# A change to a kernel

A Trainium2 kernel in Tile. Each change is traced through the code before it is run; then its result is given, and at the end why.

## The inputs

From the reference program:

~~~python
D_MODEL = 1024
BATCH = 1
SEQ = 256
DEPTH = 2
N_MIXERS = 2
HEAD_DIM = 64
N_HEADS = D_MODEL // HEAD_DIM
MIX_WIDTH = N_HEADS * HEAD_DIM
N_KV_A = max(1, N_HEADS // 8)
N_KV_B = max(1, N_HEADS // 4)
WINDOW = 128
MOBA_BLOCK = 256
MOBA_TOPK = 3
MOBA_Q_CHUNK = 16
ROPE_THETA = 10000.0
NORM_EPS = 1e-5
NEG = -1e30
N_LAYERS_A = (DEPTH + 1) // 2
N_LAYERS_B = DEPTH // 2
IN_A = 2 * MIX_WIDTH + 2 * N_KV_A * HEAD_DIM
IN_B = 2 * MIX_WIDTH + 2 * N_KV_B * HEAD_DIM
N_ATTN_HEADS = 8
N_KV_HEADS = 2
GQA_GROUP = N_ATTN_HEADS // N_KV_HEADS
ATTN_WIDTH = N_ATTN_HEADS * HEAD_DIM
KV_WIDTH = N_KV_HEADS * HEAD_DIM
ROPE_DIM = HEAD_DIM // 4
ROPE_THETA_2 = 500000.0
DILATED_PATTERNS = ((128, 1), (512, 4), (2048, 16))
ATTN_BLOCK = 128
SSM_HEAD_DIM = 64
SSM_HEADS = 16
SSM_INNER = SSM_HEADS * SSM_HEAD_DIM
SSM_GROUPS = 2
D_STATE = 128
CONV_WIDTH = 4
CHUNK = 128
CONV_CH = SSM_INNER + 2 * SSM_GROUPS * D_STATE
MIX_WIDTH_2 = ATTN_WIDTH + SSM_INNER
Q_END = ATTN_WIDTH
def setup_inputs(seed=0):
    out = dict(first_inputs(seed))
    for name, value in second_inputs(seed + 1).items():
        if name != "x":
            out[name + "_2"] = value
    return out
def setup_inputs(seed=0):
    import zlib
    import numpy as np
    out = dict(_drawn_inputs(seed))
    spreads = {}
    factors = {'norm_g': 4.859,
     'conv_b_2': 4.152,
     'ssm_norm_2': 2.849,
     'norm_ffn_2': 3.151,
     'final_norm_2': 2.86}
    for name, (base, spread) in spreads.items():
        noise = np.random.default_rng([zlib.crc32(name.encode()), seed]).standard_normal(out[name].shape)
        drawn = base * np.exp(spread * noise) if base else spread * noise
        out[name] = __import__('jax').numpy.asarray(drawn.astype(out[name].dtype))
    for name, factor in factors.items():
        out[name] = (out[name] * factor).astype(out[name].dtype)
    return out
~~~

## The kernel

This version passes the check below. Parts that the changes do not touch are left out, as marked.

~~~python
import math
from contextlib import ExitStack
import numpy as np
import concourse.bacc as bacc
import concourse.bass as bass
import concourse.tile as tile
from concourse import mybir
from concourse.bass_utils import run_bass_kernel_spmd
F32 = mybir.dt.float32
F32R = mybir.dt.float32r
I32 = mybir.dt.int32
AF = mybir.ActivationFunctionType
OP = mybir.AluOpType
P = 128
S = 256
D = 1024
KT = 8
EPS = 1e-5
BIG = 1e30
FFN = 2816
KF = FFN // P
HALF = float(np.float32(0.5))
V_NG = 0
V_FG = V_NG + 16
V_NM = V_FG + 8
V_NF = V_NM + 16
V_FN = V_NF + 16
V_SN = V_FN + 8
V_DS = V_SN + 16
V_CB = V_DS + 16
V_CW = V_CB + 24
V_SK = V_CW + 96
V_DB = V_SK + 16
V_AL = V_DB + 32
NV = V_AL + 32
C_ID = 0
C_L = C_ID + P
C_U = C_L + P
C_MA = C_U + P
C_MB = C_MA + 384
C_MD = C_MB + 384
C_T1 = C_MD + 384
C_IV = C_T1 + 4 * S
C_SG = C_IV + 1
NCST = C_SG + 1
TWO_PI = 2.0 * math.pi
MAGIC = 12582912.0
PHASES = ["a", "b", "m0", "f0", "m1", "f1", "end"]
class Engine:
    def __init__(self, build, name, real):
        self.build, self.ename, self.real = build, name, real
    def __getattr__(self, op):
        fn = getattr(self.real, op)
        if op == "dma_start":
            return fn
        def call(*args, **kw):
            self.build.account(self.ename, op, args, kw)
            return fn(*args, **kw)
        return call
class Engines:
    def __init__(self, build, nc):
        self.sync = nc.sync
        self.tensor = Engine(build, "PE", nc.tensor)
        self.vector = Engine(build, "DVE", nc.vector)
        self.scalar = Engine(build, "ACT", nc.scalar)
        self.gpsimd = Engine(build, "POOL", nc.gpsimd)
class Chain:
    def __init__(self, gen, ready):
        self.gen = gen
        self.ready = ready
        self.last = {}
class Timed(dict):
    def __init__(self, build):
        super().__init__()
        self.build = build
        self.at = {}
    def __setitem__(self, key, value):
        super().__setitem__(key, value)
        self.at[key] = self.build.cur.ready
class Build:
    LAG = 1
    LEAD = 60
    WMIN = 12
    SPARE = 10
    RAW = 3
    PAGES = 64
    LIMIT = 1e9
    URGENT = 4
    HOP = 100.0
    AHEAD = 700.0
    HEAD = 1500.0
    CALM = 1500.0
    SWAP = 600.0
    CAPS = dict(mm=5, sc=3, tr=3, pv=2)
    def __init__(self, ctx, tc, io):
        self.tc = tc
        self.nc = Engines(self, tc.nc)
        self.clk = dict(PE=0.0, DVE=0.0, ACT=0.0, POOL=0.0)
        self.cur = Chain(None, 0.0)
        self.cur.start = 0.0
        self.count = 0
        self.io = io
        self.n = 0
        self.phase = "i"
        def pool(name, bufs, **kw):
            return ctx.enter_context(tc.tile_pool(name=name, bufs=bufs, **kw))
        self.cp = pool("const", 1)
        self.wraw = pool("wraw", self.RAW)
        self.fp = pool("f", self.PAGES)
        self.xp = pool("x", 8)
        self.up = pool("u", 2)
        self.hp = pool("h", 6)
        self.sp = pool("s", 8)
        psum = dict(space=bass.MemoryType.PSUM)
        self.pp = pool("psum", 8, **psum)
        self.banks = [0.0] * 8
        self.used = dict(mm=0, sc=0, tr=0, pv=0)
        self.sides = []
        self.live = self.wlive = self.most = 0
        self.kept = {}
        self.x = Timed(self)
        self.res = Timed(self)
        self.plan = []
        self.dma_i = self.cast_i = self.cast_k = self.cast_slot = 0
        self.seg_i = self.seg_k = self.slot = 0
        self.dma_at = 1700.0
        self.units = {}
        self.bubbles = {}
    def name(self, s):
        self.n += 1
        return f"{self.phase}__{s}{self.n}"
    def f(self, shape=(P, 2, S), n="f"):
        self.live += 1
        self.most = max(self.most, self.live)
        return self.fp.tile(list(shape), F32, tag="f", name=self.name(n))
    def drop(self, n=1):
        self.live -= n
    def r(self, shape=(P, 2, S)):
        self.live += 1
        self.most = max(self.most, self.live)
        return self.fp.tile(list(shape), F32R, tag="f", name=self.name("r"))
    def xr(self, shape=(P, 2, S)):
        return self.xp.tile(list(shape), F32R, tag="x", name=self.name("x"))
    def small(self, n=2):
        return self.sp.tile([P, n], F32, tag=f"s{n}", name=self.name("s"), bufs=24)
    def bank(self, kind, shape):
        return self.pp.tile(list(shape), F32, tag="b", name=self.name("p"))
    def cost(self, eng, op, args, kw):
        out = kw.get("out", args[0] if args else None)
        aps = [x for x in list(args) + list(kw.values()) if hasattr(x, "shape")]
        n = 1
# ... lines 152 to 155 left out
        if eng == "PE":
# ... lines 157 to 161 left out
            if n < 128:
                return 110.0 * (2 if f32 else 1)
            return n / 2.4 * (4 if f32 else 1) * 1.02
        if eng == "ACT":
            acc = "accum_out" in kw
            return (52.0 if psum else 93.0) + 0.833 * n + 93.0 * cols
        if eng == "POOL":
            return 650.0
        if op in ("tensor_copy", "tensor_scalar") and not psum:
            return 68.0 + 0.52 * n + 93.0 * cols
        return (130.0 if psum else 68.0) + 1.042 * n + 93.0 * (cols if op != "tensor_tensor_reduce" else 0)
    def account(self, eng, op, args, kw):
        c = self.cur
        dep = max([c.start] + [t for e, t in c.last.items() if e != eng])
        start = max(self.clk[eng], dep)
        end = start + self.cost(eng, op, args, kw)
        self.clk[eng] = end
        self.count += 1
        c.last[eng] = end + self.HOP
        c.ready = max(c.ready, end + self.HOP)
    def go(self, gen):
        self.sides.append(Chain(gen, self.cur.ready))
    def until(self, cond):
        while not cond():
            yield "poll"
    def calm(self):
        while max(self.clk["DVE"], self.clk["ACT"]) > self.clk["PE"] + self.CALM:
            yield "poll"
    def bank_at(self, kind):
        if self.used[kind] >= self.CAPS[kind] or not self.banks:
            return None
        if kind == "mm" and self.used["mm"] >= 3 and len(self.banks) < 4:
            return None
        return min(self.banks)
    def grab(self, kind):
        self.banks.remove(min(self.banks))
        self.used[kind] += 1
    def take(self, kind):
        while self.bank_at(kind) is None or self.bank_at(kind) > self.clk["PE"]:
            yield "poll"
        self.grab(kind)
    def give(self, kind):
        self.banks.append(self.cur.ready)
        self.used[kind] -= 1
    def get(self, *keys):
        while not all(k in self.res for k in keys):
            yield "poll"
        self.cur.ready = max([self.cur.ready] + [self.res.at[k] for k in keys])
        if self.cur.ready > self.clk["PE"]:
            yield "wait"
    def step_sides(self):
        more = True
        nxt = []
        while more:
            more = False
            nxt = []
            for c in list(self.sides):
                if c.ready > self.clk["PE"]:
                    nxt.append(c.ready)
                    continue
                busy = max(self.clk["DVE"], self.clk["ACT"]) - self.LIMIT
                if busy > self.clk["PE"]:
# ... lines 224 to 236 left out
                self.cur = before
        return min(nxt) if nxt else None
    def seg(self, key, w, unit, k0, k1, kt, xkey, done, mode="T", last=None):
        for a in range(k0, k1, 8):
            self.plan.append(dict(key=key, w=w, unit=unit, k0=a, k1=min(a + 8, k1), kt=kt, xkey=xkey, done=done,
                                  mode=mode, phase=self.phase))
    def feed_dma(self, cut=1):
        s = self.plan[self.dma_i]
        before = self.cur
        n = s["k1"] - s["k0"]
        if "raw" not in s:
            s["raw"] = self.wraw.tile([P, n, S], F32, tag="raw", name=self.name("raw"))
            s["at"], s["parts"] = [], {}
        m = n // cut
        a = len(s["at"])
        self.cur = Chain(None, 0.0)
        if s["mode"] == "dt":
            self.load(s["raw"][:, :, 0:16], s["w"], 64 * n)
        else:
            self.load(s["raw"][:, a:a + m, :], s["w"][s["unit"], :, s["k0"] + a:s["k0"] + a + m, :], 1024 * m)
        s["at"] += [self.cur.ready] * m
        self.cur = before
        if len(s["at"]) < n:
            return
        self.dma_i += 1
    def feed(self):
        nc = self.nc
        while self.dma_i < len(self.plan) and self.dma_i - self.cast_i < self.RAW:
            self.feed_dma()
        while self.cast_i < self.dma_i and self.cast_slot < self.slot + self.LEAD:
# ... lines 267 to 270 left out
            s = self.plan[self.cast_i]
            k = s["k0"] + self.cast_k
            n = min(2, s["k1"] - k)
            c = 16 if s["mode"] == "dt" else S
            if self.wlive >= self.WMIN and self.wlive + self.live + self.SPARE > self.PAGES:
                return
            self.wlive += 2
            hi = self.fp.tile([P, n, c], F32R, tag="f", name=self.name("hi"))
            lo = self.fp.tile([P, n, c], F32R, tag="f", name=self.name("lo"))
            raw = s["raw"][:, self.cast_k:self.cast_k + n, 0:c]
            at = s["at"][self.cast_k + n - 1]
            self.cur = Chain(None, at)
            self.cur.start = at
            if self.clk["DVE"] + self.SWAP < self.clk["ACT"]:
                nc.vector.tensor_copy(hi, raw)
            else:
                nc.scalar.activation(hi, raw, AF.Copy)
            nc.vector.tensor_sub(lo, raw, hi.bitcast(F32))
            for i in range(n):
                s["parts"][k + i] = (hi[:, i, :], lo[:, i, :], self.cur.ready)
            self.cast_k += n
            self.cast_slot += n
            if s["k0"] + self.cast_k == s["k1"]:
                self.cast_i += 1
                self.cast_k = 0
    def slot_ready(self):
        s = self.plan[self.seg_i]
        k = s["k0"] + self.seg_k
        if (s["xkey"], k) not in self.x or k not in s.get("parts", ()):
            return None
        t = max(self.x.at[s["xkey"], k], s["parts"][k][2])
        if k == 0:
            b = self.bank_at("mm")
            if b is None:
                return None
            t = max(t, b)
        return t
    def emit_slot(self):
        nc = self.nc
        s = self.plan[self.seg_i]
        self.phase = s["phase"]
        k = s["k0"] + self.seg_k
        kt = s["kt"]
        hi, lo, at = s["parts"].pop(k)
        self.cur = Chain(None, at)
        self.cur.start = at
        xh, xl = self.x[s["xkey"], k]
        if k == 0:
            self.grab("mm")
            self.units[s["key"]] = self.bank("mm", (16, S) if s["mode"] == "dt" else (P, 2, S))
        ps = self.units[s["key"]]
        for m in range(1 if s["mode"] == "dt" else 2):
            c = slice(m * P, (m + 1) * P)
            if s["mode"] == "T":
                trio = ((hi[:, c], xh), (hi[:, c], xl), (lo[:, c], xh))
            elif s["mode"] == "dt":
                trio = ((hi, xh), (hi, xl), (lo, xh))
            else:
                trio = ((xh[:, c], hi), (xl[:, c], hi), (xh[:, c], lo))
            out = ps if s["mode"] == "dt" else ps[:, m, :]
            for i, (a, b) in enumerate(trio):
                nc.tensor.matmul(out, a, b, start=(k == 0 and m == 0 and i == 0), stop=(k == kt - 1 and i == 2),
                                 skip_group_check=True)
        self.seg_k += 1
        self.slot += 1
        if (k - s["k0"]) % 2 == 1 or k + 1 == s["k1"]:
            self.wlive -= 2
            if s["unit"] == 3 and s["xkey"] not in PHASES:
                self.drop(2)
        if s["k0"] + self.seg_k == s["k1"]:
            self.seg_i += 1
            self.seg_k = 0
# ... lines 343 to 362 left out
    def setup(self):
        nc, io = self.nc, self.io
        self.cst = self.cp.tile([P, NCST], F32, name="cst")
        self.vec = self.cp.tile([P, NV], F32, name="vec")
        self.ident = self.cst[:, C_ID:C_ID + P]
        self.t1 = self.cst[:, C_T1:C_T1 + 4 * S].rearrange("p (t s) -> p t s", s=S)
        self.ones = self.cp.tile([P, 2], F32, name="ones")
        nc.gpsimd.memset(self.ones, 1.0)
        self.mhalf = self.cp.tile([P, 2], F32, name="mhalf")
        nc.gpsimd.memset(self.mhalf, -0.5)
    def setup_late(self):
        nc = self.nc
        self.nsk = self.cp.tile([P, 16], F32, name="nsk")
        nc.vector.tensor_scalar(self.nsk, self.vec[:, V_SK:V_SK + 16], -1.0, None, op0=OP.mult)
        self.vec2 = self.cp.tile([P, 120], F32, name="vec2")
        nc.vector.tensor_scalar(self.vec2, self.vec[:, V_CB:V_CB + 120], HALF, None, op0=OP.mult)
        self.gfm = self.cp.tile([P, KT], F32, name="gfm")
        nc.vector.tensor_mul(self.gfm, self.vec[:, V_FG:V_FG + KT], self.vec[:, V_NM:V_NM + KT])
        self.ea = self.cp.tile([P, 32], F32, name="ea")
        nc.scalar.activation(self.ea, self.vec[:, V_AL:V_AL + 32], AF.Exp)
        self.t2 = self.cp.tile([P, 4, S], F32, name="t2")
        self.identr = self.cp.tile([P, P], F32R, name="identr")
        nc.scalar.activation(self.identr, self.ident, AF.Copy)
        self.negr = self.cp.tile([P, P], F32R, name="negr")
        nc.scalar.activation(self.negr, self.cst[:, C_L:C_L + P], AF.Copy, scale=-BIG)
        yield 1
    def v(self, off, i):
        return self.vec[:, off + i:off + i + 1]
    def rotary_tables(self):
        nc = self.nc
        yield from self.get(("k", "b"))
        posi = self.fp.tile([P, S], I32, tag="f", name="posi")
# ... lines 395 to 428 left out
    def split_scaled(self, h, off, u, key, g=None):
        nc = self.nc
        xh, xl = self.xr(), self.xr()
        g = self.vec if g is None else g
        gi = [g[:, off + 2 * u + i:off + 2 * u + i + 1] for i in range(2)]
        for i in range(2):
            nc.scalar.activation(xh[:, i, :], h[:, i, :], AF.Copy, scale=gi[i])
        yield 1
        for i in range(2):
            nc.vector.scalar_tensor_tensor(xl[:, i, :], h[:, i, :], gi[i], xh[:, i, :].bitcast(F32),
                                           op0=OP.mult, op1=OP.subtract)
            self.x[key, 2 * u + i] = (xh[:, i, :], xl[:, i, :])
    def columns(self, accs, ns):
# ... lines 442 to 479 left out
        return cols
    def rows(self, rc, key, half=True):
        nc = self.nc
        yield from self.take("tr")
# ... lines 484 to 495 left out
        if key in PHASES:
# ... lines 497 to 502 left out
    def keep(self, key, n=1):
        self.kept[key] = self.kept.get(key, 0) + n
    def norm(self, accs, key, n=D, half=True):
        cols = yield from self.columns(accs, n)
        yield 2
        if len(cols) == 2:
            yield from self.rows(cols[1], key)
            yield from self.rows(cols[0], (key, "first"), half=False)
            self.keep(key, 1)
        else:
            yield from self.rows(cols[0], key, half)
    def scaled(self, out, src, scale):
        act = self.cost("ACT", "activation", (out, src), dict(scale=scale))
        dve = self.cost("DVE", "tensor_scalar", (out, src), dict(scale=scale))
        if max(self.clk["ACT"], self.cur.ready) + act <= max(self.clk["DVE"], self.cur.ready) + dve:
            self.nc.scalar.activation(out, src, AF.Copy, scale=scale)
        else:
            self.nc.vector.tensor_scalar(out, src, scale, None, op0=OP.mult)
    def both(self, row):
        return row[:, None, :].to_broadcast([P, 2, S])
    def tables(self, base, row, key):
        nc = self.nc
        for i, n in ((1, "tk"), (0, "tq")):
            t = self.f(n=n)
            nc.vector.tensor_mul(t, base[:, 2 * i:2 * i + 2, :], self.both(row))
            self.res[n, key] = t
            self.keep(key)
            yield 1
    def rope(self, ps, nt, tab, mask, key, give=True):
        nc = self.nc
        rot, a = self.f((P, nt, S), n="rot"), self.f((P, nt, S), n="rope")
# ... lines 534 to 548 left out
    def v_tokens(self, ps, row, key):
# ... lines 550 to 563 left out
        self.res[key] = vk
    def kv_unit(self, key, base, mask):
        def done(ps):
            yield 1
            yield from self.get(("tk", key))
            row = self.res["row", key]
            yield from self.rope(ps[:, 0:1, :], 1, self.res["tk", key], mask, ("k", key), give=False)
            yield from self.v_tokens(ps[:, 1, :], row, ("v", key))
            self.give("mm")
        return done
    def q_unit(self, key, u, mask):
        def done(ps):
            yield 1
            yield from self.get(("tq", key))
            yield from self.rope(ps, 2, self.res["tq", key], mask, ("q", key, u))
        return done
    def gate_unit(self, key, u):
        def done(ps):
            nc = self.nc
            yield 1
            yield from self.get(("rowh", key))
            zh, t = self.f(n="zh"), self.f(n="gt")
            nc.vector.tensor_mul(zh, ps, self.both(self.res["rowh", key]))
            self.give("mm")
            yield self.LAG
            nc.scalar.activation(t, zh, AF.Tanh)
            yield self.LAG
            nc.vector.scalar_tensor_tensor(t, t, 1.0, zh, op0=OP.add, op1=OP.mult)
            self.drop()
            self.res["z", key, u] = t
        return done
    def head(self, q, k, rows, mask, sink, key, last):
        nc = self.nc
        yield from self.take("sc")
# ... lines 598 to 638 left out
        self.res["pt", key] = pt
    def attention(self, key, units, kname, vcols, mask, sinks, finish):
        nc = self.nc
        for u in range(units):
            yield from self.get(("q", key, u), ("k", key), ("v", key))
            q = self.res["q", key, u]
            for j in range(2):
                for hf in range(2):
                    rows = slice(64 * hf, 64 * hf + 64)
                    self.go(self.head(q[:, j, :], kname(u), rows, mask, None if sinks is None else sinks(u, j, hf),
                                      (key, u, j, hf), j == 1 and hf == 1))
                    self.cur.ready = max(self.cur.ready, self.clk["PE"]) + self.HEAD
                    yield "wait"
                    yield from self.calm()
                self.go(self.pv(key, u, j, vcols, finish))
    def pv(self, key, u, j, vcols, finish):
        nc = self.nc
        yield from self.get(*[("pt", (key, u, j, hf)) for hf in range(2)])
        if j == 0:
            yield from self.take("pv")
            self.res["po", key, u] = self.bank("pv", (P, 2, S))
        else:
            yield from self.get(("po", key, u))
        yield 1
# ... lines 663 to 670 left out
        if j == 1:
            yield 1
            yield from finish(u, po)
    def split(self, o, key, u):
        nc = self.nc
        oh, ol = self.r(), self.r()
        nc.scalar.activation(oh, o, AF.Copy)
        yield self.LAG
        nc.vector.tensor_sub(ol, o, oh.bitcast(F32))
        self.drop()
        for i in range(2):
            self.x[key, 2 * u + i] = (oh[:, i, :], ol[:, i, :])
    def gated_finish(self, key, okey):
        def finish(u, po):
            yield from self.get(("z", key, u))
            o = self.f(n="o")
            self.nc.vector.tensor_mul(o, po, self.res["z", key, u])
            self.drop()
            self.give("pv")
            yield self.LAG
            yield from self.split(o, okey, u)
        return finish
    def out_unit(self, key, u, hkey, hnext, scale, final=False):
        def done(ps):
            nc = self.nc
            yield 1
            yield from self.get(("h", hkey, u))
            hn = self.hp.tile([P, 2, S], F32, tag="h", name=self.name("h"))
            nc.vector.tensor_add(hn, ps, self.res["h", hkey, u])
            self.give("mm")
            self.res["h", hnext, u] = hn
            yield 1
            if scale is not None:
                self.go(self.split_scaled(hn, u=u, key=hnext, **scale(u)))
            self.go(self.squares(hn, hnext, u))
        return done
    def squares(self, h, key, u):
        nc = self.nc
        kinds = ("sq", "sg") if key == "m0" else ("sq",)
        sqs = []
        for kind in kinds:
            sq = self.f(n="sq")
            if kind == "sq":
                nc.scalar.activation(sq, h, AF.Square)
            else:
                for i in range(2):
                    nc.scalar.activation(sq[:, i, :], h[:, i, :], AF.Square, scale=self.v(V_FG, 2 * u + i))
            sqs.append(sq)
        yield 1
        for kind, sq in zip(kinds, sqs):
            if u:
                yield from self.get((kind, key, u - 1))
                nc.vector.tensor_add(sq, sq, self.res[kind, key, u - 1])
                self.drop()
            self.res[kind, key, u] = sq
        if u == 3:
            yield from self.norm([self.res[kind, key, 3] for kind in kinds], key)
    def plan_out(self, key, w, kt, cut, hkey, hnext, scale):
        for u in range(3):
            self.seg((key, u), w, u, 0, cut, kt, key, None)
        for u in range(3):
            self.seg((key, u), w, u, cut, kt, kt, key, self.out_unit(key, u, hkey, hnext, scale))
        self.seg((key, 3), w, 3, 0, kt, kt, key, self.out_unit(key, 3, hkey, hnext, scale))
    def plan_a(self):
        w = self.io["wa"]
        mask = [(i + 16) % 32 for i in range(32)]
        def unit(i, done, mode="T"):
            self.seg(("a", i), w, i, 0, KT, KT, "a", done, mode)
        unit(0, self.kv_unit("a", self.t1, mask))
        unit(1, self.q_unit("a", 0, mask))
        unit(2, self.q_unit("a", 1, mask))
        unit(5, self.gate_unit("a", 0))
        unit(3, self.q_unit("a", 2, mask))
        unit(6, self.gate_unit("a", 1))
        unit(4, self.q_unit("a", 3, mask))
        unit(7, self.gate_unit("a", 2))
        unit(8, self.gate_unit("a", 3))
        def side():
            yield from self.get(("row", "a"), "t1")
            yield from self.tables(self.t1, self.res["row", "a"], "a")
            yield from self.get(("v", "a"), ("k", "a"))
            k, v = self.res["k", "a"], self.res["v", "a"]
            yield from self.attention("a", 4, lambda u: k[:, 0, :], lambda u, b, hf: v[:, b, 64 * hf:64 * hf + 64],
                                      C_MA, lambda u, j, hf: 2 * u + j + 8 * hf, self.gated_finish("a", "ao"))
        self.go(side())
    def v_unit_tok(self, key):
        def done(ps):
            yield 1
            yield from self.get(("rc", key))
            rc = self.res["rc", key]
            vt = self.f(n="vt")
            for b in range(2):
                self.nc.scalar.activation(vt[:, b, :], ps[:, b, :], AF.Copy, scale=rc[:, b:b + 1])
            self.give("mm")
            self.keep(key)
            self.res["v", key] = vt
        return done
    def k_unit(self, key, mask):
        def done(ps):
            yield 1
            yield from self.get(("tk", key))
            yield from self.rope(ps, 2, self.res["tk", key], mask, ("k", key))
        return done
    def plan_b(self):
        w = self.io["wb"]
        mask = [(i + 16) % 32 for i in range(32)]
        def unit(i, done, mode="T"):
            self.seg(("b", i), w, i, 0, KT, KT, "b", done, mode)
        unit(0, self.k_unit("b", mask))
        unit(1, self.v_unit_tok("b"), "tok")
        unit(2, self.q_unit("b", 0, mask))
        unit(3, self.q_unit("b", 1, mask))
        unit(6, self.gate_unit("b", 0))
        unit(4, self.q_unit("b", 2, mask))
        unit(7, self.gate_unit("b", 1))
        unit(5, self.q_unit("b", 3, mask))
        unit(8, self.gate_unit("b", 2))
        unit(9, self.gate_unit("b", 3))
        def side():
            yield from self.get(("row", "b"))
            yield from self.tables(self.t1, self.res["row", "b"], "b")
            yield from self.get(("v", "b"), ("k", "b"))
            k, v = self.res["k", "b"], self.res["v", "b"]
            def vcols(u, b, hf):
                g = 2 * (u // 2) + hf
                return v[:, b, 64 * g:64 * g + 64]
            yield from self.attention("b", 4, lambda u: k[:, u // 2, :], vcols, C_MB, None,
                                      self.gated_finish("b", "bo"))
        self.go(side())
    def conv_unit(self, l, t0, key):
        def done(ps):
            nc = self.nc
            mk = f"m{l}"
            yield 1
            yield from self.get(("row", mk))
            up = self.up.tile([P, 2, S + 4], F32, tag="u", name=self.name("u"))
            nc.gpsimd.memset(up[:, :, 0:3], 0.0)
            nc.vector.tensor_mul(up[:, :, 3:3 + S], ps, self.both(self.res["row", mk]))
            self.give("mm")
            yield self.LAG
            acc = self.f(n="acc")
            def wc(i, j):
                o = 24 + (l * 12 + t0 + i) * 4 + j
                return self.vec2[:, o:o + 1]
            for i in range(2):
                b = self.vec2[:, l * 12 + t0 + i:l * 12 + t0 + i + 1]
                nc.scalar.activation(acc[:, i, :], up[:, i, 3:3 + S], AF.Identity, bias=b, scale=wc(i, 3))
            yield self.LAG
            for j in range(3):
                for i in range(2):
                    nc.vector.scalar_tensor_tensor(acc[:, i, :], up[:, i, j:j + S], wc(i, j), acc[:, i, :],
                                                   op0=OP.mult, op1=OP.add)
                yield 1
            t = self.f(n="xs")
            yield 1
            nc.scalar.activation(t, acc, AF.Tanh)
            yield self.LAG
            nc.vector.scalar_tensor_tensor(t, t, 1.0, acc, op0=OP.add, op1=OP.mult)
            self.drop()
            if key[0] != "xs":
                self.keep(mk)
            self.res[key] = t
        return done
    def t3(self):
        return self.sp.tile([P, 2, 16], F32, tag="t32", name=self.name("t"), bufs=12)
    def dt_unit(self, l):
        def done(ps):
            nc = self.nc
            mk = f"m{l}"
            yield 1
            dT = self.sp.tile([16, S], F32, tag="dT", name=self.name("dT"), bufs=1)
# ... lines 842 to 848 left out
            yield 1
            yield from self.get(("rc", mk))
            rc = self.res["rc", mk]
            d = self.t3()
            bias = self.vec[:, V_DB + 16 * l:V_DB + 16 * l + 16]
# ... lines 854 to 875 left out
            yield 1
            dt, a = self.t3(), self.t3()
            nc.vector.scalar_tensor_tensor(dt, d, 0.0, s, op0=OP.max, op1=OP.add)
            yield 1
            for b in range(2):
                nc.vector.scalar_tensor_tensor(a[:, b, :], dt[:, b, :], -1.0, self.ea[:, 16 * l:16 * l + 16],
                                               op0=OP.mult, op1=OP.mult)
            self.res["dt", l] = dt
            yield 1
            yield from self.take("tr")
# ... lines 886 to 892 left out
            bias = self.sp.tile([P, 3, 16], F32, tag="bias", name=self.name("bias"), bufs=2)
# ... lines 894 to 896 left out
            self.res["a", l] = (a, bias)
        return done
    def cb_chain(self, l):
        nc = self.nc
        yield from self.get(("B", l), ("C", l))
        bt, ct = self.res["B", l], self.res["C", l]
        for key, r, c in (("cb0", slice(0, P), slice(0, S)), ("cb1", slice(P, S), slice(P, S))):
# ... lines 904 to 914 left out
    def decay(self, l, u, c):
# ... lines 916 to 928 left out
        if c == 1:
            yield 1
            m = self.f((P, 4, P), n="m")
            for h in range(4):
                nc.scalar.activation(m[:, h, :], ps[:, h, :], AF.Exp, bias=bias[:, 2, 4 * u + h:4 * u + h + 1])
            ms.append((m, ("cb0", l), slice(P, S), 2))
            yield 1
        nc.tensor.matmul(ps, self.identr, self.negr[:, None, :].to_broadcast([P, 4, P]), start=False, stop=True,
                         skip_group_check=True)
        yield 1
        m = self.f((P, 4, P), n="m")
        for h in range(4):
            nc.scalar.activation(m[:, h, :], ps[:, h, :], AF.Exp, bias=bias[:, c, 4 * u + h:4 * u + h + 1])
        ms.append((m, (f"cb{c}", l), slice(0, P), c))
        self.give("sc")
        for m, k, cols, i in ms:
# ... lines 945 to 948 left out
    def state_inputs(self, l, u):
        nc = self.nc
        yield from self.get(("xs", l, u), ("dt", l))
        xu, dt = self.res["xs", l, u], self.res["dt", l]
        yield 1
        yield from self.take("tr")
# ... lines 955 to 960 left out
        for c in range(2):
            nc.vector.tensor_mul(g[:, c, :, :], tr[:, c, :, :].rearrange("p i (h d) -> p (i h) d", d=64),
                                 dt[:, c, 4 * u:4 * u + 4].unsqueeze(2).to_broadcast([P, 4, 64]))
        self.give("tr")
        self.res["xg", l, u] = g
# ... lines 966 to 968 left out
    def scan_out(self, l, u):
        nc = self.nc
        mk, ok = f"m{l}", f"mo{l}"
        yield from self.get(*[("m", l, u, i) for i in range(3)], ("xg", l, u))
        xg = self.res["xg", l, u]
# ... lines 974 to 977 left out
        for j in range(2):
            for part in range(3):
                for h in (2 * j, 2 * j + 1):
                    o = po[64 * (h % 2):64 * (h % 2) + 64, j, :]
                    args = ((o[:, 0:P], xg[:, 0, h, :], ms[0][:, h, :], True, True),
                            (o[:, P:S], xg[:, 0, h, :], ms[2][:, h, :], True, False),
                            (o[:, P:S], xg[:, 1, h, :], ms[1][:, h, :], False, True))[part]
                    nc.tensor.matmul(*args[:3], start=args[3], stop=args[4], skip_group_check=True)
            if j == 0:
# ... lines 987 to 992 left out
        self.give("pv")
        yield from self.get(("z", mk, u))
        yield 1
        nc.vector.tensor_mul(y, y, self.res["z", mk, u])
        self.drop()
        yield self.LAG
# ... lines 999 to 1003 left out
        yield self.LAG
        yield from self.get(("y", l, u - 1))
        nc.vector.tensor_add(sq, sq, self.res["y", l, u - 1][1])
        self.drop()
        yield from self.norm([sq], ("g", l, u // 2), 512, half=False)
        rw = self.res["row", ("g", l, u // 2)]
        for v in (u - 1, u):
            yield 1
            y = self.res["y", l, v][0]
            for i in range(2):
                nc.vector.scalar_tensor_tensor(y[:, i, :], y[:, i, :], self.v(V_SN, 8 * l + 2 * v + i), rw,
                                               op0=OP.mult, op1=OP.mult)
            self.go(self.split(y, ok, 2 + v))
        self.drop(self.kept.pop(("g", l, u // 2)))
    def plan_m(self, l):
        w = self.io["w2"][l]
        mk, ok = f"m{l}", f"mo{l}"
        mask = [i + 8 if i < 8 else (i - 8 if i < 16 else i) for i in range(32)]
        def unit(i, done):
            self.seg((mk, i), w, i, 0, KT, KT, mk, done)
        unit(0, self.kv_unit(mk, None, mask))
        unit(1, self.q_unit(mk, 0, mask))
        unit(2, self.q_unit(mk, 1, mask))
        self.seg((mk, "dt"), self.io["wdt"][l], 0, 0, KT, KT, mk, self.dt_unit(l), "dt")
        unit(3, self.conv_unit(l, 8, ("B", l)))
        unit(4, self.conv_unit(l, 10, ("C", l)))
        unit(5, self.conv_unit(l, 0, ("xs", l, 0)))
        unit(6, self.conv_unit(l, 2, ("xs", l, 1)))
        unit(9, self.gate_unit(mk, 0))
        unit(7, self.conv_unit(l, 4, ("xs", l, 2)))
        unit(10, self.gate_unit(mk, 1))
        unit(8, self.conv_unit(l, 6, ("xs", l, 3)))
        unit(11, self.gate_unit(mk, 2))
        unit(12, self.gate_unit(mk, 3))
        def finish(u, po):
            o = self.f(n="o")
            self.nc.scalar.activation(o, po, AF.Copy)
            self.give("pv")
            yield self.LAG
            yield from self.split(o, ok, u)
        def side():
            if l == 0:
                yield from self.get("t2")
            yield from self.get(("row", mk))
            yield from self.tables(self.t2, self.res["row", mk], mk)
            yield from self.get(("v", mk), ("k", mk))
            k, v = self.res["k", mk], self.res["v", mk]
            yield from self.attention(mk, 2, lambda u: k[:, 0, :], lambda u, b, hf: v[:, b, 64 * hf:64 * hf + 64],
                                      C_MD, None, finish)
        def residual():
            yield from self.get(("row", (mk, "first")), *[("h", mk, u) for u in range(4)])
            rf = self.res["row", (mk, "first")]
            for u in range(4):
                t = self.hp.tile([P, 2, S], F32, tag="h", name=self.name("h"))
                for i in range(2):
                    self.nc.vector.scalar_tensor_tensor(t[:, i, :], self.res["h", mk, u][:, i, :],
                                                        self.v(V_FG, 2 * u + i), rf, op0=OP.mult, op1=OP.mult)
                    yield 2
                self.res["h", "m0x", u] = t
        self.go(side())
        self.go(self.cb_chain(l))
        if l == 0:
            self.go(residual())
        for u in range(4):
            for c in range(2):
                self.go(self.decay(l, u, c))
            self.go(self.state_inputs(l, u))
            self.go(self.scan_out(l, u))
    def up_unit(self, l, u):
        def done(ps):
            nc = self.nc
            fk, ok = f"f{l}", f"fo{l}"
            yield 1
            yield from self.get(("row", fk))
            t = self.f(n="up")
            nc.vector.tensor_mul(t, ps, self.both(self.res["row", fk]))
            self.give("mm")
            yield 1
            yield from self.get(("z", fk, u))
            nc.vector.tensor_mul(t, t, self.res["z", fk, u])
            self.drop()
            yield self.LAG
            yield from self.split(t, ok, u)
        return done
    def plan_f(self, l):
        fk = f"f{l}"
        for u in range(KF // 2):
            self.seg((fk, "g", u), self.io["wg"][l], u, 0, KT, KT, fk, self.gate_unit(fk, u))
            self.seg((fk, "u", u), self.io["wu"][l], u, 0, KT, KT, fk, self.up_unit(l, u))
    def final(self):
        nc = self.nc
        yield from self.get(("row", "end"))
        row = self.res["row", "end"]
        for u in range(4):
            t = self.f(n="fin")
            for i in range(2):
                nc.vector.scalar_tensor_tensor(t[:, i, :], self.res["h", "end", u][:, i, :],
                                               self.v(V_FN, 2 * u + i), row, op0=OP.mult, op1=OP.mult)
            nc.sync.dma_start(out=self.io["out"][:, 2 * u:2 * u + 2, :], in_=t)
    def load(self, out, src, n):
        self.nc.sync.dma_start(out=out, in_=src)
        self.dma_at = max(self.dma_at, self.clk["PE"] + 1600.0) + 0.355 * n + 30.0
        self.cur.ready = max(self.cur.ready, self.dma_at + 900.0)
    def load_x(self, u):
        t = self.hp.tile([P, 2, S], F32, tag="h", name=self.name("h"))
        self.load(t, self.io["x"][:, 2 * u:2 * u + 2, :], 2048)
        self.res["h", "a", u] = t
    def first_loads(self):
        c = self.cst
        self.load(self.vec, self.io["vec"], 4 * NV)
        for u in range(4):
            self.load_x(u)
            self.feed_dma(4)
        self.load(c[:, 0:C_MA], self.io["cst"][:, 0:C_MA], 4 * C_MA)
        self.res["consts"] = True
        self.feed_dma()
        self.load(c[:, C_T1:NCST], self.io["cst"][:, C_T1:NCST], 4 * (NCST - C_T1))
        self.load(c[:, C_MA:C_MA + 384], self.io["cst"][:, C_MA:C_MA + 384], 4 * 384)
        self.res["t1"] = True
        self.feed_dma()
        for x in (C_MB, C_MD):
            self.load(c[:, x:x + 384], self.io["cst"][:, x:x + 384], 4 * 384)
        self.cur.ready = 0.0
    def start(self):
        for u in range(4):
            yield from self.get(("h", "a", u))
            self.go(self.split_scaled(self.res["h", "a", u], V_NG, u, "a"))
        for u in range(4):
            yield "wait"
            self.go(self.squares(self.res["h", "a", u], "a", u))
        yield from self.get("consts")
        yield from self.setup_late()
    def run(self):
        nc, io = self.nc, self.io
        self.setup()
        self.go(self.start())
        self.phase = "a"
        self.plan_a()
        self.phase = "ao"
        self.plan_out("ao", io["wo"][0], KT, 6, "a", "b", lambda u: dict(off=V_NG + KT))
        self.go(self.rotary_tables())
        self.phase = "b"
        self.plan_b()
        self.phase = "bo"
        self.plan_out("bo", io["wo"][1], KT, 6, "b", "m0", lambda u: dict(off=0, g=self.gfm))
        for l in range(2):
            self.phase = f"m{l}"
            self.plan_m(l)
            self.phase = f"mo{l}"
            self.plan_out(f"mo{l}", io["wo2"][l], 12, 8, "m0x" if l == 0 else "m1", f"f{l}",
                          lambda u, l=l: dict(off=V_NF + KT * l))
            self.phase = f"f{l}"
            self.plan_f(l)
            self.phase = f"fo{l}"
            nxt = "m1" if l == 0 else "end"
            for u in range(4):
                self.seg((f"fo{l}", u), io["wd"][l], u, 0, KF, KF, f"fo{l}",
                         self.out_unit(f"fo{l}", u, f"f{l}", nxt,
                                       (lambda u: dict(off=V_NM + KT)) if l == 0 else None))
        self.go(self.final())
        self.first_loads()
        self.run_plan()
def _units(w, cols):
    k = w.shape[0]
    t = w[:, cols].reshape(k // P, P, -1, 256)
    return np.ascontiguousarray(t.transpose(2, 1, 0, 3))
def _feat(v):
    return v.reshape(-1, P).T
# ... lines 1172 to 1198 left out
HEAD_PERM = list(range(0, 16)) + list(range(32, 48)) + list(range(16, 32)) + list(range(48, 64))
def _head_cols(base, heads, perm=None):
    perm = list(range(64)) if perm is None else perm
    return [base + 64 * h + d for h in heads for d in perm]
def _pack(a):
# ... lines 1204 to 1211 left out
              + list(range(768, 1792)))
    every = list(range(D))
    io = {}
    io["x"] = np.ascontiguousarray(a["x"][0].T.reshape(KT, P, S).transpose(1, 0, 2))
    io["wa"] = _units(a["w_in_a"][0], cols_a)
    io["wb"] = _units(a["w_in_b"][0], cols_b)
    io["wo"] = np.stack([_units(a["w_out"][0][_head_cols(0, pa)], every),
                         _units(a["w_out"][1][_head_cols(0, pb)], every)])
    io["w2"] = np.stack([_units(a["w_in_2"][l], cols_2) for l in range(2)])
    io["wdt"] = np.stack([np.ascontiguousarray(a["w_in_2"][l][:, 3328:3344].reshape(KT, P, 16).transpose(1, 0, 2))
                          for l in range(2)])
    rows = _head_cols(0, pd) + list(range(512, 1536))
    io["wo2"] = np.stack([_units(a["w_out_2"][l][rows], every) for l in range(2)])
    ff = list(range(FFN))
    io["wg"] = np.stack([_units(a["w_gate_2"][l], ff) for l in range(2)])
    io["wu"] = np.stack([_units(a["w_up_2"][l], ff) for l in range(2)])
    io["wd"] = np.stack([_units(a["w_down_2"][l], every) for l in range(2)])
    vec = np.empty((P, NV), np.float32)
    vec[:, V_NG:V_NG + 16] = _feat(a["norm_g"])
    vec[:, V_FG:V_FG + 8] = _feat(a["final_g"])
    vec[:, V_NM:V_NM + 16] = _feat(a["norm_mix_2"])
    vec[:, V_NF:V_NF + 16] = _feat(a["norm_ffn_2"])
    vec[:, V_FN:V_FN + 8] = _feat(a["final_norm_2"])
    vec[:, V_SN:V_SN + 16] = _feat(a["ssm_norm_2"])
    vec[:, V_DS:V_DS + 16] = _feat(np.repeat(a["d_skip_2"], 64, axis=1))
# ... lines 1237 to 1245 left out
def build(tc, io):
    with ExitStack() as ctx:
        ctx.enter_context(tc.manual_schedule())
        b = Build(ctx, tc, io)
        b.run()
        return b
def kernel(**inputs):
    a = {k: np.asarray(v) for k, v in inputs.items()}
    arrays = _pack(a)
    nc = bacc.Bacc("TRN2", target_bir_lowering=False, num_devices=1)
    io = {k: nc.dram_tensor(k, v.shape, mybir.dt.from_np(v.dtype), kind="ExternalInput").ap()
          for k, v in arrays.items()}
    io["out"] = nc.dram_tensor("out", (P, KT, S), F32, kind="ExternalOutput").ap()
    with tile.TileContext(nc) as tc:
        build(tc, io)
    r = run_bass_kernel_spmd(nc, [arrays], core_ids=[0])
    o = r.results[0]["out"]
    return np.ascontiguousarray(o.transpose(1, 0, 2).reshape(1, D, S).transpose(0, 2, 1))
~~~

## The check

Each version is built for the chip and then run in the instruction-level simulator with its race detector on. The run must end, and the outputs must be finite and agree with the reference within bounds. A version can fail by a data race, a semaphore race, a deadlock, NaN or inf, wrong values, a read of memory that it has not written, or a refusal by the build. The simulator fills memory that was never written with NaN and refuses most reads of bytes that still belong to an earlier tile. Tile gives a tile its slot at its first write; tiles of one tag take their slots in the order in which the code first writes them, while other ready work may be reordered; a deadlock over slots is found when the kernel is built.

## Change 1, to the kernel above

~~~diff
--- before.py
+++ after.py
@@ -89,8 +89,12 @@
     HOP = 100.0
     AHEAD = 700.0
     HEAD = 1500.0
-    CALM = 1500.0
-    SWAP = 600.0
+    CALM = 2500.0
+    ORDER_M = "kv q0 q1 dt B C x0 x1 z0 x2 z1 x3 z2 z3"
+    ATT_LAST = False
+    CUT_M = 8
+    CUT_IN = 6
+    SWAP = 300.0
     CAPS = dict(mm=5, sc=3, tr=3, pv=2)
     def __init__(self, ctx, tc, io):
         self.tc = tc
@@ -116,6 +120,7 @@
         self.banks = [0.0] * 8
         self.used = dict(mm=0, sc=0, tr=0, pv=0)
         self.sides = []
+        self.ups = 0
         self.live = self.wlive = self.most = 0
         self.kept = {}
         self.x = Timed(self)
@@ -251,7 +256,7 @@
         a = len(s["at"])
         self.cur = Chain(None, 0.0)
         if s["mode"] == "dt":
-            self.load(s["raw"][:, :, 0:16], s["w"], 64 * n)
+            self.load(s["raw"][:, :, 0:16], s["w"][:, s["k0"]:s["k1"], :], 64 * n)
         else:
             self.load(s["raw"][:, a:a + m, :], s["w"][s["unit"], :, s["k0"] + a:s["k0"] + a + m, :], 1024 * m)
         s["at"] += [self.cur.ready] * m
@@ -731,11 +736,25 @@
         for u in range(3):
             self.seg((key, u), w, u, cut, kt, kt, key, self.out_unit(key, u, hkey, hnext, scale))
         self.seg((key, 3), w, 3, 0, kt, kt, key, self.out_unit(key, 3, hkey, hnext, scale))
+    def plan_in(self, lst):
+        c = self.CUT_IN
+        for n, (key, w, i, xkey, done, mode) in enumerate(lst):
+            if n == 0:
+                self.seg(key, w, i, 0, c, KT, xkey, None, mode)
+                continue
+            if n == 1:
+                self.seg(key, w, i, 0, c, KT, xkey, None, mode)
+                p = lst[0]
+                self.seg(p[0], p[1], p[2], c, KT, KT, p[3], p[4], p[5])
+                self.seg(key, w, i, c, KT, KT, xkey, done, mode)
+                continue
+            self.seg(key, w, i, 0, KT, KT, xkey, done, mode)
     def plan_a(self):
         w = self.io["wa"]
         mask = [(i + 16) % 32 for i in range(32)]
+        lst = []
         def unit(i, done, mode="T"):
-            self.seg(("a", i), w, i, 0, KT, KT, "a", done, mode)
+            lst.append((("a", i), w, i, "a", done, mode))
         unit(0, self.kv_unit("a", self.t1, mask))
         unit(1, self.q_unit("a", 0, mask))
         unit(2, self.q_unit("a", 1, mask))
@@ -745,6 +764,8 @@
         unit(4, self.q_unit("a", 3, mask))
         unit(7, self.gate_unit("a", 2))
         unit(8, self.gate_unit("a", 3))
+        for key, w, i, xkey, done, mode in lst:
+            self.seg(key, w, i, 0, KT, KT, xkey, done, mode)
         def side():
             yield from self.get(("row", "a"), "t1")
             yield from self.tables(self.t1, self.res["row", "a"], "a")
@@ -774,8 +795,9 @@
     def plan_b(self):
         w = self.io["wb"]
         mask = [(i + 16) % 32 for i in range(32)]
+        lst = []
         def unit(i, done, mode="T"):
-            self.seg(("b", i), w, i, 0, KT, KT, "b", done, mode)
+            lst.append((("b", i), w, i, "b", done, mode))
         unit(0, self.k_unit("b", mask))
         unit(1, self.v_unit_tok("b"), "tok")
         unit(2, self.q_unit("b", 0, mask))
@@ -786,6 +808,7 @@
         unit(5, self.q_unit("b", 3, mask))
         unit(8, self.gate_unit("b", 2))
         unit(9, self.gate_unit("b", 3))
+        self.plan_in(lst)
         def side():
             yield from self.get(("row", "b"))
             yield from self.tables(self.t1, self.res["row", "b"], "b")
@@ -803,6 +826,8 @@
             mk = f"m{l}"
             yield 1
             yield from self.get(("row", mk))
+            yield from self.until(lambda: self.ups < 2)
+            self.ups += 1
             up = self.up.tile([P, 2, S + 4], F32, tag="u", name=self.name("u"))
             nc.gpsimd.memset(up[:, :, 0:3], 0.0)
             nc.vector.tensor_mul(up[:, :, 3:3 + S], ps, self.both(self.res["row", mk]))
@@ -820,7 +845,10 @@
                 for i in range(2):
                     nc.vector.scalar_tensor_tensor(acc[:, i, :], up[:, i, j:j + S], wc(i, j), acc[:, i, :],
                                                    op0=OP.mult, op1=OP.add)
-                yield 1
+                if j < 2:
+                    yield 1
+            self.ups -= 1
+            yield 1
             t = self.f(n="xs")
             yield 1
             nc.scalar.activation(t, acc, AF.Tanh)
@@ -1013,34 +1041,32 @@
             for i in range(2):
                 nc.vector.scalar_tensor_tensor(y[:, i, :], y[:, i, :], self.v(V_SN, 8 * l + 2 * v + i), rw,
                                                op0=OP.mult, op1=OP.mult)
-            self.go(self.split(y, ok, 2 + v))
+            self.go(self.split(y, ok, v + (0 if self.ATT_LAST else 2)))
         self.drop(self.kept.pop(("g", l, u // 2)))
     def plan_m(self, l):
         w = self.io["w2"][l]
         mk, ok = f"m{l}", f"mo{l}"
         mask = [i + 8 if i < 8 else (i - 8 if i < 16 else i) for i in range(32)]
-        def unit(i, done):
-            self.seg((mk, i), w, i, 0, KT, KT, mk, done)
-        unit(0, self.kv_unit(mk, None, mask))
-        unit(1, self.q_unit(mk, 0, mask))
-        unit(2, self.q_unit(mk, 1, mask))
-        self.seg((mk, "dt"), self.io["wdt"][l], 0, 0, KT, KT, mk, self.dt_unit(l), "dt")
-        unit(3, self.conv_unit(l, 8, ("B", l)))
-        unit(4, self.conv_unit(l, 10, ("C", l)))
-        unit(5, self.conv_unit(l, 0, ("xs", l, 0)))
-        unit(6, self.conv_unit(l, 2, ("xs", l, 1)))
-        unit(9, self.gate_unit(mk, 0))
-        unit(7, self.conv_unit(l, 4, ("xs", l, 2)))
-        unit(10, self.gate_unit(mk, 1))
-        unit(8, self.conv_unit(l, 6, ("xs", l, 3)))
-        unit(11, self.gate_unit(mk, 2))
-        unit(12, self.gate_unit(mk, 3))
+        units = {"kv": (0, self.kv_unit(mk, None, mask)), "q0": (1, self.q_unit(mk, 0, mask)),
+                 "q1": (2, self.q_unit(mk, 1, mask)), "B": (3, self.conv_unit(l, 8, ("B", l))),
+                 "C": (4, self.conv_unit(l, 10, ("C", l)))}
+        for u in range(4):
+            units[f"x{u}"] = (5 + u, self.conv_unit(l, 2 * u, ("xs", l, u)))
+            units[f"z{u}"] = (9 + u, self.gate_unit(mk, u))
+        lst = []
+        for name in self.ORDER_M.split():
+            if name == "dt":
+                lst.append(((mk, "dt"), self.io["wdt"][l], 0, mk, self.dt_unit(l), "dt"))
+            else:
+                i, done = units[name]
+                lst.append(((mk, i), w, i, mk, done, "T"))
+        self.plan_in(lst)
         def finish(u, po):
             o = self.f(n="o")
             self.nc.scalar.activation(o, po, AF.Copy)
             self.give("pv")
             yield self.LAG
-            yield from self.split(o, ok, u)
+            yield from self.split(o, ok, u + (4 if self.ATT_LAST else 0))
         def side():
             if l == 0:
                 yield from self.get("t2")
@@ -1087,9 +1113,11 @@
         return done
     def plan_f(self, l):
         fk = f"f{l}"
+        lst = []
         for u in range(KF // 2):
-            self.seg((fk, "g", u), self.io["wg"][l], u, 0, KT, KT, fk, self.gate_unit(fk, u))
-            self.seg((fk, "u", u), self.io["wu"][l], u, 0, KT, KT, fk, self.up_unit(l, u))
+            lst.append(((fk, "g", u), self.io["wg"][l], u, fk, self.gate_unit(fk, u), "T"))
+            lst.append(((fk, "u", u), self.io["wu"][l], u, fk, self.up_unit(l, u), "T"))
+        self.plan_in(lst)
     def final(self):
         nc = self.nc
         yield from self.get(("row", "end"))
@@ -1150,7 +1178,7 @@
             self.phase = f"m{l}"
             self.plan_m(l)
             self.phase = f"mo{l}"
-            self.plan_out(f"mo{l}", io["wo2"][l], 12, 8, "m0x" if l == 0 else "m1", f"f{l}",
+            self.plan_out(f"mo{l}", io["wo2"][l], 12, self.CUT_M, "m0x" if l == 0 else "m1", f"f{l}",
                           lambda u, l=l: dict(off=V_NF + KT * l))
             self.phase = f"f{l}"
             self.plan_f(l)
@@ -1221,6 +1249,8 @@
     io["wdt"] = np.stack([np.ascontiguousarray(a["w_in_2"][l][:, 3328:3344].reshape(KT, P, 16).transpose(1, 0, 2))
                           for l in range(2)])
     rows = _head_cols(0, pd) + list(range(512, 1536))
+    if Build.ATT_LAST:
+        rows = rows[512:] + rows[:512]
     io["wo2"] = np.stack([_units(a["w_out_2"][l][rows], every) for l in range(2)])
     ff = list(range(FFN))
     io["wg"] = np.stack([_units(a["w_gate_2"][l], ff) for l in range(2)])
~~~

### Trace

1. Hunks in order.
- Constants: `CALM` 1500→2500 and `SWAP` 600→300 steer only the emission model. `ORDER_M`, `ATT_LAST = False`, `CUT_M = 8` and `CUT_IN = 6` are new.
- `self.ups = 0` is a new build-time counter.
- `feed_dma`: the "dt" source becomes `s["w"][:, k0:k1, :]`.
- `plan_in`: the first two units of a list are cut into k 0..5 and k 6..7 and interleaved. This touches tag "raw" shapes, "hi"/"lo" in tag "f", PSUM tag "b" and `used["mm"]`.
- `plan_a`: units are collected, then emitted by a `for key, w, i, xkey, done, mode` loop.
- `plan_b`: goes through `plan_in`.
- `conv_unit`: `ups` gates the tag "u" tile (bufs 2), and one yield moves.
- `scan_out` and `finish`: the split index depends on `ATT_LAST`.
- `plan_m`, `plan_f`: lists go through `plan_in`.
- `run`: the literal 8 becomes `CUT_M`.
- `_pack`: row rotation under `ATT_LAST`.

2. Neutral hunks. With `ATT_LAST` false, `v + 2` equals the old `2 + v`, `u + 0` equals `u`, and `rows` is not rotated. `CUT_M` is 8. "dt" is fourth in `ORDER_M` (n = 3), so it gets `seg(key, w, i, 0, KT, ...)`. Then `k0:k1` is 0:8, the whole `[P, 8, 16]` tensor, matching `raw[:, :, 0:16]`.

3. Does the `plan_a` loop clobber names that closures use? It rebinds `w`, `i`, `key` and `done` in `plan_a`. `w` is rebound to the same `io["wa"]`. `side` reads `k`, `v` and literals, and the `done` closures were built with their own arguments. The segments come out in the old order, 0,1,2,5,3,6,4,7,8.

4. `plan_m` mapping against the old list: kv→0, q0→1, q1→2, dt, B→3 (t0 8), C→4 (t0 10), x0→5 (t0 0), x1→6 (t0 2), z0→9, x2→7 (t0 4), z1→10, x3→8 (t0 6), z2→11, z3→12. Order, weight units and conv offsets are the same.

5. `plan_in` run by hand for "b". The segments are (b,0) k0..5 with done None, (b,1) k0..5 "tok" with done None, (b,0) k6..7 with `k_unit`, (b,1) k6..7 with `v_unit_tok`, then whole units.
- `p[0], p[1], p[2], c, KT, KT, p[3], p[4], p[5]` maps to key, w, unit, k0=6, k1=8, kt=8, xkey, done, mode, which is correct.
- In `feed_dma`, n=6 gives raw `[128, 6, 256]` from k 0:6, and n=2 gives k 6:8. Both are under the 8-slice maximum of tag "raw".
- In `feed`, pairs are (0,1), (2,3), (4,5), then (6,7) with `cast_k` 0 and `k = k0 + cast_k` = 6. `s["at"][cast_k + n - 1]` is index 1 of 2.
- `wlive` rises by 2 per pair and falls by 2 at `(k - k0) % 2 == 1`, so three pairs plus one pair balance.
- `first_loads` calls `feed_dma(4)` on the unsplit first "a" unit, so m = 2 holds.

6. Does the interleave break accumulation? `emit_slot` creates `self.units[key]` only at `k == 0`, and the k=6 segment fetches the same tile by key. Each tile is `(P, 2, S)` fp32, 2·256·4 = 2048 bytes, one full bank, and two live tiles never share a bank. `start` is set only at k=0, m=0, i=0. The Trainium skill, PSUM — Partial Sum Buffer, says that flag clears the written-bits of its own bank only, on the quadrants written. So the start of (b,1) leaves the bits of (b,0) alone. At k=0, m=1 finds cleared bits and overwrites, and k=6,7 add onto set bits. `stop` falls at k = kt−1 = 7. Each sum still covers all eight k in order. The dispatch of `done`, including None, is left out; `plan_out` already passes None for a first part.

7. Does the `self.drop(2)` line fire wrongly? It needs `s["unit"] == 3` and an xkey outside `PHASES`. The xkeys in `plan_in` are "b", "m0", "m1", "f0" and "f1", all in `PHASES`, so `live` is not touched.

8. Can the tag "x" slots deadlock? `split_scaled` takes two tiles per u, 8 in total, equal to bufs 8. The k=6,7 inputs come from `out_unit` u=3 of the previous phase. Its matmuls precede the new segments in the plan and read `self.r()` tiles in tag "f". The old x tiles they replace were last read by the previous in-phase, also earlier in the plan. No x write waits on a later segment.

9. Can "mm" banks stall the emission? At entry, up to four out units may hold banks. (b,0) takes a fifth only if `len(self.banks) >= 4`, otherwise `bank_at` returns None. `out_unit` gives its bank right after `tensor_add`, which needs only `("h", hkey, u)`. Both open units therefore get banks in time. The k=6 segments need no new bank, since `slot_ready` asks only at `k == 0`. `norm` takes "tr" banks, and the rule for `used["mm"] >= 3` leaves at least three free. In `plan_f`, gate 0's `done` fires before up 0's. `up_unit` gives its bank before `get(("z", fk, u))`.

10. `ups`. A chain passes `until`, then does `self.ups += 1` and allocates `up` with no yield between, so at most two are open. `self.ups -= 1` follows the j=2 `scalar_tensor_tensor` reads, the last reads of `up`. A third tile's first write, the gpsimd memset, is emitted after all readers of a previous tile. Columns 0..2 are set by the memset and 3..258 by `tensor_mul`; the j=2 read spans 2..257. The waiting chain holds an "mm" bank, but the two chains ahead have already given theirs and use only `yield self.LAG` and `yield 1`. The counter returns to zero before layer 1.

11. `SWAP` sends more "hi" casts to `nc.vector.tensor_copy(hi, raw)`, SBUF to SBUF with non-overlapping tiles. Whichever engine rounds `hi`, `lo = raw − hi` is taken from the stored `hi`, so the three-term product keeps its accuracy. The next DVE op reads `hi`, and Tile tracks that dependency.

12. Does the looser `CALM` overrun the 64 "f" pages? Heads are released earlier, so more page tiles may be live at once. The only printed guard is `wlive + live + SPARE > PAGES` in `feed`, with 10 spare pages. `self.f` itself does not block. The allocations in `head`, and parts of `step_sides` and `run_plan`, are left out, so the peak cannot be formed. Each head still passes `take("sc")` with cap 3 and the `HEAD` delay of 1500. An overrun, or a tag "h", "s2" or "t32" write emitted before its slot's last reader, could show as a slot deadlock at build.

13. Weighing. No printed line gives a wrong index, an unwritten read or an illegal operand. The riskiest new access is the resumed accumulation at k=6 after another unit's start. It is closed by `ps = self.units[s["key"]]` on a full-bank tile with `start` tied to `k == 0`. The remaining risk is possible only, not shown: a slot deadlock from the shifted emission order. The forecast is a pass.

Verdict before the run: it passes the check (chance of passing: 80 in 100).

### Result

The version passed the check.

## Why change 1 passed

A near version deadlocked:

~~~text
DeadlockException: Deadlock detected!
Tile m0__u821_3680 (needed by I-3681, InstMemset from kernel.py::58) is waiting for a slot of tag 'u' of pool 'u' (bufs=2); all of that tag's slots are held by m0__u795_3516, m0__u804_3596.
Tile m0__raw828_3726 (needed by I-3727, InstDMACopy from kernel.py::1126) is waiting for a slot of tag 'raw' of pool 'wraw' (bufs=3); all of that tag's slots are held by m0__raw757_3355, m0__raw788_3471, m0__raw807_3622.
If the tiles on a line above must be live at the same time, raise bufs= for their tag or give some of them another tag.
  line 1283, in kernel: with tile.TileContext(nc) as tc:
~~~

From that version to this one:

~~~diff
--- before.py
+++ after.py
@@ -121,4 +121,5 @@
         self.used = dict(mm=0, sc=0, tr=0, pv=0)
         self.sides = []
+        self.ups = 0
         self.live = self.wlive = self.most = 0
         self.kept = {}
@@ -826,4 +827,6 @@
             yield 1
             yield from self.get(("row", mk))
+            yield from self.until(lambda: self.ups < 2)
+            self.ups += 1
             up = self.up.tile([P, 2, S + 4], F32, tag="u", name=self.name("u"))
             nc.gpsimd.memset(up[:, :, 0:3], 0.0)
@@ -843,5 +846,8 @@
                     nc.vector.scalar_tensor_tensor(acc[:, i, :], up[:, i, j:j + S], wc(i, j), acc[:, i, :],
                                                    op0=OP.mult, op1=OP.add)
-                yield 1
+                if j < 2:
+                    yield 1
+            self.ups -= 1
+            yield 1
             t = self.f(n="xs")
             yield 1
~~~

The weak place is tag "u" (`pool("u", 2)`). `ORDER_M` plans B, C, x0 and x1 back to back, four `conv_unit` chains that each take an `up` tile.

The rule comes from the message: with bufs=2, a third tile's first write waits for a slot. In the near version the memset I-3681 on m0__u821_3680 waits while m0__u795_3516 and m0__u804_3596 hold both slots. Nothing there limited open chains. The third chain's `tensor_mul` likely stood on VectorE ahead of the holders' remaining `scalar_tensor_tensor` reads; under `tc.manual_schedule()` each engine issues its instructions in the order in which the kernel wrote them. The message does not name this cycle. The "raw" wait of I-3727 is likely downstream, since the differing lines do not touch it. Tile found the deadlock while building, so no program existed.

Here `until(lambda: self.ups < 2)` and `self.ups += 1` precede the allocation with no yield between. `self.ups -= 1` follows the j=2 reads, and `if j < 2` removes the yield before it. A third memset is thus emitted only after every read of one holder.

The original kernel had no gate. It was likely protected only by emission timing, which `plan_in`, `CALM` and `SWAP` shift; which of them exposed the fault is not run.

The trace in hindsight. The forecast was right. Step 10 decided it: at most two `up` tiles open, with the decrement after the j=2 reads (columns 2..257 of the written 0..258).

Step 1 says `CALM` and `SWAP` "steer only the emission model". `SWAP` also picks VectorE or ScalarE for the "hi" cast, as step 11 corrects.

Step 13 ranked the resumed accumulation at k=6 as the riskiest access and named a slot deadlock as the remaining risk; the near run, which lacks the `ups` gate, failed by such a deadlock, on tag "u".

Step 6 rested on the left-out `done` dispatch, and step 12 on left-out allocations. The pass settles, for this build, step 12's doubts over "f" pages and slot deadlocks; it settles nothing about the chip.

To carry over. When a change shifts the emission order of interleaved generator chains that draw on a tag with small `bufs`, count how many chains can hold a tile at once. Check that the limiting counter drops only after the tile's last read is emitted.
